# Transformer layer with stick-breaking attention, gated recurrence and gated feed-forward

A Trainium2 kernel in Tile, and a series of changes to it. Each change is traced through the code, then its result is given.

Most float32 matrix operands are split into a high and a low float32r part, and `mm3` adds three matmuls per block in PSUM. The projections, the two mixers, the merge and the first norm run from rotating slots: raw weights in tag `wr`, split weights in tag `w`, activations in tag `g`. The feed-forward then runs as chains of seven products over precombined operands, with gated blocks parked in DRAM `gd` and the residual in `rd`, and hooks after chosen products reload them. The last four blocks of the down projection and the second norm finish the layer. Tile's tracked dependencies order engines and DMAs, the PE takes matmuls in code order inside `tc.manual_schedule`, and `after` adds a few explicit DMA dependencies.

## The inputs

The reference program's inputs, by name, type and shape:

~~~text
x: float32 [1, 1024, 1024]
p: float32 [1, 1, 1024, 256]
lb_logits: float32 [1, 512]
w_in: float32 [1, 1024, 5632]
hg_norm_g: float32 [1, 512]
w_a: float32 [1, 512, 1024]
w_b: float32 [1, 512, 1024]
w_out: float32 [1, 1024, 1024]
ln1_g: float32 [1, 1024]
ln1_b: float32 [1, 1024]
w_up: float32 [1, 1024, 5632]
conv_w: float32 [1, 3, 5632]
conv_b: float32 [1, 5632]
w_down: float32 [1, 2816, 1024]
w_pe: float32 [1, 256, 1024]
w_pg: float32 [1, 1024, 1024]
ln2_g: float32 [1, 1024]
ln2_b: float32 [1, 1024]
~~~

## The kernel

This version passes the check below. Parts that the changes do not touch are left out, as marked.

~~~python
from contextlib import ExitStack
import concourse.bass as bass
import concourse.tile as tile
from concourse import mybir
from concourse._compat import with_exitstack
F32 = mybir.dt.float32
F32R = mybir.dt.float32r
U8 = mybir.dt.uint8
AF = mybir.ActivationFunctionType
ALU = mybir.AluOpType
PSUM = bass.MemoryType.PSUM
P = 128
D = 1024
T = 1024
KB = D // P
NFF = 22
ALPHA = 2.0 ** 0.25
LN_EPS = 1e-5
RMS_EPS = 1e-6
F_FLOOR = 1e-30
NP = 3
NG = 3
NS = 2 * NP * NG
AHEAD = 5
NM = 896
WW = 1.0
TT = 3
LAG = 2
PATTERN = "wwawaw"
@with_exitstack
def layer_kernel(ctx, tc, xT, pT, w_in, w_a, w_b, w_out, w_up, w_dn, w_down, w_pe, w_pg,
                 cols, conv, sbm, hgm, idn, g2r, b2r, outT, outR):
    nc = tc.nc
    cst = ctx.enter_context(tc.tile_pool(name="cst", bufs=1))
    wp = ctx.enter_context(tc.tile_pool(name="wp", bufs=7))
    gp = ctx.enter_context(tc.tile_pool(name="gp", bufs=39))
    dr = ctx.enter_context(tc.tile_pool(name="dr", bufs=1, space=bass.MemoryType.DRAM))
    hp = ctx.enter_context(tc.tile_pool(name="hp", bufs=6))
    sm = ctx.enter_context(tc.tile_pool(name="sm", bufs=4))
    psB = ctx.enter_context(tc.tile_pool(name="psB", bufs=3, space=PSUM))
    psC = ctx.enter_context(tc.tile_pool(name="psC", bufs=1, space=PSUM))
    psA = tc.alloc_tile_pool(name="psA", bufs=3, space=PSUM)
    psD = tc.alloc_tile_pool(name="psD", bufs=1, space=PSUM)
    nz = [3]
    def X(name):
        return gp.tile([P, T], F32R, tag="g", name=name)
    def G(name, dt=F32, shape=None):
        return gp.tile(shape or [P, T], dt, tag="g", name=name)
    def H(name, dt=F32):
        return hp.tile([P, 512], dt, tag="h", name=name)
    def W(name, dt=F32R):
        return wp.tile([P, T], dt, tag="w", name=name)
    def WR(name):
        return wp.tile([P, T], F32, tag="wr", name=name, bufs=4)
    def A(name):
        return psA.tile([P, 512], F32, tag="a", name=name)
    def B(name):
        return psB.tile([P, 512], F32, tag="b", name=name)
    def Z(name):
        nz[0] += 1
        if nz[0] % 4 == 0:
            return psD.tile([P, 512], F32, tag="d", name=name)
        return B(name)
    def C(name):
        return psC.tile([P, 512], F32, tag="c", name=name)
    mm = nc.tensor.matmul
    def split(hi, lo, src):
        nc.scalar.copy(out=hi, in_=src)
        nc.vector.tensor_tensor(out=lo, in0=src, in1=hi.bitcast(F32), op=ALU.subtract)
    def load_w(src, name, view=None):
        raw = WR("wr_" + name)
        nc.sync.dma_start(out=raw, in_=src)
        hi = W("wh_" + name)
        lo = W("wl_" + name)
        nc.scalar.copy(out=hi, in_=raw)
        for c in (slice(0, 512), slice(512, T)):
            nc.vector.tensor_tensor(out=lo[:, c], in0=raw[:, c], in1=hi[:, c].bitcast(F32), op=ALU.subtract)
        return hi, lo
    def mm3(ps, ah, al, bh, bl, start, stop, more=False):
        mm(ps, lhsT=ah, rhs=bh, start=start, stop=False, skip_group_check=more)
        mm(ps, lhsT=ah, rhs=bl, start=False, stop=False, skip_group_check=more)
        return mm(ps, lhsT=al, rhs=bh, start=False, stop=stop, skip_group_check=more)
    def proj(ps, wh, wl, mh, ml, nkb, halves=(0, 1), kb_outer=False):
        if kb_outer:
            order = [(h, k) for k in range(nkb) for h in halves]
        else:
            order = [(h, k) for h in halves for k in range(nkb)]
        for h, k in order:
            c = slice(h * 512, h * 512 + 512)
            o = ps[:, c] if ps.shape[-1] == T else ps
            mm3(o, wh(k), wl(k), mh(k)[:, c], ml(k)[:, c], k == 0, k == nkb - 1)
    def unit_fm(u):
        hi, lo = u
        h3 = hi.rearrange("p (k c) -> p k c", c=P)
        l3 = lo.rearrange("p (k c) -> p k c", c=P)
        return (lambda k: h3[:, k, :]), (lambda k: l3[:, k, :])
    xh, xl = [], []
    wqk = []
    for c, nm in ((16, "q0"), (20, "k0")):
        raw = WR("wr_" + nm)
        hi = W("wh_" + nm)
        lo = W("wl_" + nm)
        wqk.append((w_in[c], raw, hi, lo))
    def load_qk(i, cs):
        src, raw, hi, lo = wqk[i]
        nc.sync.dma_start(out=raw[:, cs], in_=src[:, cs])
        split(hi[:, cs], lo[:, cs], raw[:, cs])
    def load_x(k, cuts):
        xr = G(f"xr{k}")
        xh.append(X(f"xh{k}"))
        xl.append(X(f"xl{k}"))
        for c0, c1 in zip(cuts, cuts[1:]):
            nc.sync.dma_start(out=xr[:, c0:c1], in_=xT[k][:, c0:c1])
            split(xh[k][:, c0:c1], xl[k][:, c0:c1], xr[:, c0:c1])
    load_qk(0, slice(0, 256))
# ... lines 116 to 120 left out
    load_qk(1, slice(256, 1024))
    for k in range(3, KB):
        load_x(k, (0, 1024))
    ident = cst.tile([P, P], F32, name="ident")
    nc.sync.dma_start(out=ident, in_=idn)
    idm = cst.tile([P, 2, P], F32R, name="idm")
    sraw = H("sraw")
    nc.sync.dma_start(out=sraw[:, :P], in_=sbm)
    nc.scalar.copy(out=idm[:, 0, :], in_=ident)
    nc.scalar.copy(out=idm[:, 1, :], in_=sraw[:, :P])
    mhg = cst.tile([P, NM], U8, name="mhg")
    mraw = G("mraw")
    nc.sync.dma_start(out=mraw[:, :NM], in_=hgm)
    nc.vector.tensor_copy(out=mhg, in_=mraw[:, :NM])
    M0 = mhg[:, 0:256]
    M1 = mhg[:, 256:448].rearrange("p (b i) -> p b i", i=3)
    M1D = mhg[:, 448:512]
    MH = mhg[:, 512:NM].rearrange("p (l t) -> p l t", l=3)
    cl = cst.tile([P, 40], F32, name="cl")
    nc.sync.dma_start(out=cl, in_=cols)
    cv = cst.tile([P, 2 * NFF, 4], F32, name="cv")
    nc.sync.dma_start(out=cv, in_=conv)
    g1, b1, g2, b2 = (cl[:, 8 * i:8 * i + 8] for i in range(4))
    gn = cl[:, 32:36]
    lbl = cl[:, 36:40]
    one_d = cst.tile([P, 1], F32, name="one_d")
    nc.vector.memset(one_d, 1.0 / D)
    ones = one_d.to_broadcast([P, P])
    one1 = cst.tile([P, 1], F32, name="one1")
    nc.vector.memset(one1, 1.0)
    mhalf = cst.tile([P, 8], F32, name="mhalf")
    nc.vector.memset(mhalf, -0.5)
    lmax = cst.tile([P, 4], F32, name="lmax")
    nc.vector.tensor_copy(out=lmax, in_=lbl)
    lex = cst.tile([P, 4], F32, name="lex")
    nc.vector.tensor_tensor(out=lex, in0=lbl, in1=lmax, op=ALU.subtract)
    nc.scalar.activation(lex, lex, AF.Exp)
    lsum = cst.tile([P, 4], F32, name="lsum")
    nc.vector.reciprocal(out=lsum, in_=lex)
    lsm = cst.tile([P, 4], F32, name="lsm")
    nc.vector.tensor_tensor(out=lsm, in0=lex, in1=lsum, op=ALU.mult)
    lb = cst.tile([P, 4], F32, name="lb")
    nc.vector.tensor_tensor(out=lb, in0=lsm, in1=lsm, op=ALU.subtract)
    omlb = cst.tile([P, 4], F32, name="omlb")
    nc.vector.tensor_scalar(out=omlb, in0=lb, scalar1=-1.0, scalar2=1.0, op0=ALU.mult, op1=ALU.add)
    XH, XL = (lambda k: xh[k]), (lambda k: xl[k])
    jobs = []
    state = {"job": 0, "chunk": 0, "credit": 0.0}
    CH = 0.65
    def add_fm(c, name, evac):
        job = {"name": name}
        def load():
            job["u"] = load_w(w_in[c], name)
        def part(i, h, ks):
            if h not in job:
                job[h] = A(f"pi_{name}{h}")
            wh, wl = unit_fm(job["u"])
            cs = slice(h * 512, h * 512 + 512)
            for k in ks:
                job["last"] = mm3(job[h], wh(k), wl(k), xh[k][:, cs], xl[k][:, cs], k == 0, k == KB - 1)
        parts = [(h, (k,)) for h in range(2) for k in range(8)]
        job["load"] = load
        job["parts"] = [(lambda i=i, h=h, ks=ks: part(i, h, ks)) for i, (h, ks) in enumerate(parts)]
        def out(h):
            evac(job[h], h, slice(h * 512, h * 512 + 512))
        job["evac"] = {7: lambda: out(0), 15: lambda: out(1)}
        jobs.append(job)
    def add_qk0(units, evacs):
        job = {"name": "k0", "load": lambda: None}
        def part(k):
            for i in range(2):
                wh, wl = unit_fm(units[i])
                for h in range(2):
                    if k == 0:
                        job[i, h] = Z(f"pi_qk{i}{h}")
                    cs = slice(h * 512, h * 512 + 512)
                    mm3(job[i, h], wh(k), wl(k), xh[k][:, cs], xl[k][:, cs], k == 0, k == KB - 1)
        def out():
            for i in range(2):
                for h in range(2):
                    evacs[i](job[i, h], h, slice(h * 512, h * 512 + 512))
        job["parts"] = [lambda k=k: part(k) for k in range(KB)]
        job["evac"] = {KB - 1: out}
        jobs.append(job)
    def add_tm(c, name, evac):
        job = {"name": name}
        def load():
            us = [load_w(w_in[c + i], f"{name}{i}") for i in range(2)]
            job["h"] = [u[0].rearrange("p (k c) -> p k c", c=256) for u in us]
            job["l"] = [u[1].rearrange("p (k c) -> p k c", c=256) for u in us]
        def part(tb, kq):
            if tb % 2 == 0 and kq == 0:
                job["ps"] = A(f"pt_{name}{tb}")
            o = job["ps"][:, (tb % 2) * 256:(tb % 2) * 256 + 256]
            ts = slice(tb * P, tb * P + P)
            for k in (2 * kq, 2 * kq + 1):
                kh = k // 4
                wh, wl = job["h"][kh][:, k % 4, :], job["l"][kh][:, k % 4, :]
                mm(o, lhsT=xh[k][:, ts], rhs=wh, start=k == 0, stop=False)
                mm(o, lhsT=xl[k][:, ts], rhs=wh, start=False, stop=False)
                mm(o, lhsT=xh[k][:, ts], rhs=wl, start=False, stop=k == KB - 1)
        job["load"] = load
        job["parts"] = [(lambda tb=tb, kq=kq: part(tb, kq)) for tb in range(8) for kq in range(4)]
        job["evac"] = {8 * i + 7: (lambda i=i: evac(i, job["ps"])) for i in range(4)}
        jobs.append(job)
    def load_job(i):
        if i < len(jobs) and not jobs[i].get("loaded"):
            jobs[i]["loaded"] = True
            jobs[i]["load"]()
    def chunk():
        i = state["job"]
# ... lines 232 to 246 left out
    def fill(us):
        state["credit"] += us
        while state["credit"] >= CH / 2:
            state["credit"] -= CH
            if not chunk():
                state["credit"] = 0.0
                return
    def need(name):
        job = next(j for j in jobs if j["name"] == name)
        while not job.get("done"):
            chunk()
    def need_parts(name, n):
        i = [x["name"] for x in jobs].index(name)
        while state["job"] < i or (state["job"] == i and state["chunk"] < n):
            chunk()
    def left(until):
        n, i = -state["chunk"], state["job"]
        while i < len(jobs):
            n += len(jobs[i]["parts"])
            if jobs[i]["name"] == until:
                break
            i += 1
        return n * CH
    qk = [None] * 4
    v2 = [None] * 4
    ob = [None] * 4
    def q_out(p):
        def evac(psq, h, c):
            if h == 0:
                qk[p] = (G(f"qsa{p}", F32R), G(f"qsb{p}", F32R))
            qa, qb = qk[p]
            nc.scalar.copy(out=qa[0:64, c], in_=psq[0:64])
            nc.vector.tensor_tensor(out=qa[64:128, c], in0=psq[0:64], in1=qa[0:64, c].bitcast(F32), op=ALU.subtract)
            nc.scalar.copy(out=qb[64:128, c], in_=psq[64:128])
            nc.vector.tensor_tensor(out=qb[0:64, c], in0=psq[64:128], in1=qb[64:128, c].bitcast(F32), op=ALU.subtract)
        return evac
    def k_out(p):
        def evac(psk, h, c):
            if h == 0:
                qk[p] = qk[p] + tuple(G(f"{nm}{p}", F32R) for nm in ("kca", "kcb", "kla", "klb"))
            ka, kb, la, lb_ = qk[p][2:]
            for hi, lo, r, ro in ((ka, la, slice(0, 64), slice(64, 128)), (kb, lb_, slice(64, 128), slice(0, 64))):
                nc.scalar.copy(out=hi[r, c], in_=psk[r])
                nc.vector.tensor_copy(out=hi[ro, c], in_=hi[r, c].bitcast(F32))
                for o in (r, ro):
                    nc.vector.tensor_tensor(out=lo[o, c], in0=psk[r], in1=hi[r, c].bitcast(F32), op=ALU.subtract)
        return evac
    def add_q(p):
        add_fm(16 + p, f"q{p}", q_out(p))
    def add_k(p):
        add_fm(20 + p, f"k{p}", k_out(p))
    def add_vb(half):
        def evac(tp, ps):
            pv = ps.rearrange("p (t h d) -> p t h d", t=2, h=4)
            for i in range(2):
                if tp == 0:
                    v2[2 * half + i] = []
                if tp % 2 == 0:
                    t = G(f"v2_{2 * half + i}{tp}", F32R)
                    v2[2 * half + i].append(t.rearrange("p (t h c) -> p t h c", t=4, h=2))
                dst = v2[2 * half + i][-1][:, 2 * (tp % 2):2 * (tp % 2) + 2]
                src = pv[:, :, 2 * i:2 * i + 2, :]
                nc.scalar.copy(out=dst[:, :, :, 0:64], in_=src)
                nc.vector.tensor_tensor(out=dst[:, :, :, 64:128], in0=src,
                                        in1=dst[:, :, :, 0:64].bitcast(F32), op=ALU.subtract)
        add_tm(24 + 2 * half, f"vb{half}", evac)
    def sb_names(p, hd):
        r = slice(0, 64) if hd == 0 else slice(64, 128)
        ro = slice(64, 128) if hd == 0 else slice(0, 64)
        return r, ro, f"{p}{hd}"
    def sb_weights(p, hd, tb, ws):
# ... lines 318 to 322 left out
        W = (tb + 1) * P
# ... lines 324 to 342 left out
    def sb_apply(p, hd, i, ws):
        r, ro, nm = sb_names(p, hd)
        av = C(f"av{nm}{i}")
        def transposed(b):
# ... lines 347 to 356 left out
            return wh, wl
        def weigh(b, wt, lo):
            for s2 in range(2):
                sb = 2 * b + s2
                wide = s2 == 0 or b < i
                o = slice(0, 256) if wide else slice(P, 256)
                ms = slice(s2 * 256, s2 * 256 + (256 if wide else P))
                mm(av[:, o], lhsT=v2[p][sb // 4][:, sb % 4, hd, :], rhs=wt[:, ms],
                   start=sb == 0 and not lo, stop=b == i and s2 == 1 and lo)
# ... lines 366 to 408 left out
    def add_ia(half):
        def evac(tp, ps):
            if tp == 0:
                va[half] = []
            if tp % 2 == 0:
                va[half].append(G(f"va{half}{tp}").rearrange("p (a b) -> p a b", b=256))
            dst = va[half][-1][:, 2 * (tp % 2):2 * (tp % 2) + 2]
            nc.scalar.copy(out=dst[:, 0], in_=ps[:, 0:256])
            nc.vector.stream_shuffle(dst[:, 1], ps[:, 256:512], [31 - i for i in range(32)])
        add_tm(8 + 2 * half, f"ia{half}", evac)
    def add_ga(half):
        def evac(tp, ps):
            if tp == 0:
                sga[half] = []
            if tp % 2 == 0:
                sga[half].append(G(f"sga{half}{tp}").rearrange("p (a b) -> p a b", b=256))
            dst = sga[half][-1][:, 2 * (tp % 2):2 * (tp % 2) + 2].rearrange("p a b -> p (a b)")
            nc.scalar.activation(dst, ps, AF.Sigmoid)
            nc.vector.tensor_tensor(out=dst, in0=ps, in1=dst, op=ALU.mult)
        add_tm(12 + 2 * half, f"ga{half}", evac)
    hq = [None] * 4
    def add_hq(h):
        def evac_q(psq, i, c):
            if i == 0:
                hq[h] = (G(f"q{h}"),)
            q = hq[h][0]
            nc.scalar.activation(q[:, c], psq, AF.Sigmoid)
            nc.vector.tensor_tensor(out=q[:, c], in0=psq, in1=q[:, c], op=ALU.mult)
# ... lines 437 to 465 left out
    def hg_gen(h):
# ... lines 467 to 584 left out
        for hf in range(2):
# ... lines 586 to 595 left out
            ss = sm.tile([P, 8], F32, tag="ss", name=f"ss{h}{hf}")
            nc.vector.tensor_reduce(out=ss[:, 0:4], in_=sq.rearrange("p (c v) -> p c v", c=4),
                                    axis=mybir.AxisListType.X, op=ALU.add)
            nc.vector.tensor_scalar(out=ss[:, 0:4], in0=ss[:, 0:4], scalar1=1.0 / P, scalar2=RMS_EPS, op0=ALU.mult, op1=ALU.add)
            nc.gpsimd.tensor_tensor(out=ss[:, 4:8], in0=ss[:, 0:4], in1=mhalf[:, 0:4], op=ALU.pow)
# ... lines 601 to 615 left out
    def hgrn():
        for h in range(4):
            need(f"hf{h}")
            need(f"ga{h // 2}")
            rest = 26.2
            for w in hg_gen(h):
                if w:
                    fill(left(("ia1", "ga1", "gb0", "gb3")[h]) * w / max(rest, w))
                    rest -= w
    def split4(src, name):
        hs, ls = [], []
        for k in range(4):
            hs.append(G(f"{name}h{k}", F32R))
            ls.append(G(f"{name}l{k}", F32R))
            split(hs[k], ls[k], src[k])
        return (lambda k: hs[k]), (lambda k: ls[k])
    def yproj(j, u, mh, ml, name, out):
        h4 = u[0].rearrange("p (j k c) -> p j k c", j=2, k=4)
        l4 = u[1].rearrange("p (j k c) -> p j k c", j=2, k=4)
        for h in range(2):
            ps = A(f"{name}{h}")
            proj(ps, lambda k: h4[:, j % 2, k, :], lambda k: l4[:, j % 2, k, :], mh, ml, 4, halves=(h,))
            out(h, slice(h * 512, h * 512 + 512), ps)
    mg = [None] * 8
    def add_gb(j):
        def evac(ps, h, c):
            if h == 0:
                mg[j] = G(f"m{j}")
            nc.scalar.activation(mg[j][:, c], ps, AF.Sigmoid)
        add_fm(36 + j, f"gb{j}", evac)
    def merge_b(j0):
        mh, ml = split4(ob, "ob")
        for j in range(8):
            if j % 2 == 0:
                u = load_w(w_b[j // 2], f"wb{j}")
            def out(h, c, ps):
                nc.vector.tensor_tensor(out=mg[j][:, c], in0=ps, in1=mg[j][:, c], op=ALU.mult)
            yproj(j, u, mh, ml, f"yb{j}", out)
            if j + j0 < 8:
                add_gb(j + j0)
                need(f"gb{j + j0}")
    mgs = [[None, None] for _ in range(8)]
    sga_ = {}
    def gate_a(j):
        def evac(ps, h, c):
            if h == 0:
                sga_[j] = [H(f"sg{j}{i}") for i in range(2)]
            nc.scalar.activation(sga_[j][h], ps, AF.Sigmoid)
        add_fm(28 + j, f"gt{j}", evac)
        need(f"gt{j}")
# ... lines 666 to 673 left out
            def out(h, c, ps):
                t = sga_[j][h]
                mt = G(f"mm{j}{h}", F32R)
                mgs[j][h] = mt
                nc.vector.tensor_tensor(out=t, in0=ps, in1=t, op=ALU.mult)
                nc.vector.tensor_tensor(out=mg[j][:, c], in0=t, in1=mg[j][:, c], op=ALU.add)
                split(mt[:, 0:512], mt[:, 512:1024], mg[j][:, c])
            yproj(j, u, mh, ml, f"ya{j}", out)
    def ln_gen(get, c0, n, emit, name):
# ... lines 683 to 713 left out
        ss = sm.tile([P, 8], F32, tag="ss", name=f"{name}ss")
# ... lines 715 to 731 left out
    for j in range(4):
        add_gb(j)
    with tc.manual_schedule(engines={mybir.EngineType.PE}):
        stick_breaking()
        hgrn()
# ... lines 737 to 739 left out
    def after(dma, inst):
        tc.add_manual_dep(dma.ins, inst.ins.name, mybir.DependencyInfo(mybir.DependencyClass.Sync, mybir.DependencyReason.DATA),
                          reason="buffers of the stage before")
    rt = [G(f"r{j}") for j in range(8)]
    R = lambda j: rt[j]
    gt7 = next(j for j in jobs if j["name"] == "gt7")["last"]
    for j in range(8):
        after(nc.sync.dma_start(out=R(j), in_=xT[j]), gt7)
    def split_form(t, src, n=512):
        split(t[:, 0:n], t[:, n:2 * n], src)
    xf = {}
    def x1_emit(j, cs):
        nc.scalar.activation(R(j)[:, cs], R(j)[:, cs], AF.Identity, bias=b1[:, j:j + 1], scale=g1[:, j:j + 1])
        nm = ("11", "12", "21", "22")[2 * (cs.start // 512) + j // 4]
        xf[nm, j % 4] = X(f"x{nm}{j % 4}")
        split_form(xf[nm, j % 4], R(j)[:, cs])
    def x1_part(k, hf):
        t = xf["12"[hf] + "12"[k // 4], k % 4]
        return t[:, 0:512], t[:, 512:1024]
    def sums(forms, k, a11, a12, a21, a22, name):
        t, u = G(f"{name}t"), G(f"{name}u")
        s1, s2, s3, s4 = t[:, 0:512], t[:, 512:1024], u[:, 0:512], u[:, 512:1024]
        nc.gpsimd.tensor_tensor(out=s1, in0=a21, in1=a22, op=ALU.add)
        nc.vector.tensor_tensor(out=s2, in0=s1, in1=a11, op=ALU.subtract)
        nc.gpsimd.tensor_tensor(out=s3, in0=a11, in1=a21, op=ALU.subtract)
        nc.vector.tensor_tensor(out=s4, in0=a12, in1=s2, op=ALU.subtract)
        for nm, s in (("s2", s2), ("s3", s3), ("s1", s1), ("s4", s4)):
            forms[nm, k] = X(name + nm)
            split_form(forms[nm, k], s)
    def w_out_half(hf, hooks, more=()):
        cs = slice(hf * 512, hf * 512 + 512)
        us = [load_w(w_out[j], f"wo{hf}{j}") for j in range(2)]
        for j in range(8):
            if j < 6:
                us.append(load_w(w_out[j + 2], f"wo{hf}{j + 2}"))
            elif j - 6 < len(more):
                us.append(load_w(*more[j - 6]))
            wh, wl = unit_fm(us[j])
            ps = A(f"wo{hf}{j}")
            for k in range(KB):
                if (j, k) in hooks:
                    hooks[j, k]()
                mt = mgs[k][hf]
                mm3(ps, wh(k), wl(k), mt[:, 0:512], mt[:, 512:1024], k == 0, k == KB - 1)
            nc.vector.scalar_tensor_tensor(out=R(j)[:, cs], in0=R(j)[:, cs], scalar=ALPHA, in1=ps, op0=ALU.mult, op1=ALU.add)
        return us[8:]
    def load_g(src, name):
        raw = WR("wr_" + name)
        nc.sync.dma_start(out=raw, in_=src)
        hi, lo = G("h" + name, F32R), G("l" + name, F32R)
        nc.scalar.copy(out=hi, in_=raw)
        nc.gpsimd.tensor_tensor(out=lo, in0=raw, in1=hi.bitcast(F32), op=ALU.subtract)
        return hi, lo
    pp, pe_u, pl, last_pg = [], [], [], {}
    rd = dr.tile([8, P, T], F32, name="rd")
    gd = dr.tile([NFF, P, T], F32, name="gd")
    def pe_part(j):
        pl.append(G(f"pl{j}"))
        e4 = [t.rearrange("p (j k c) -> p j k c", j=4, k=2) for t in pe_u[j // 4]]
        for hf in range(2):
            pe = B(f"pe{j}{hf}")
            proj(pe, lambda k: e4[0][:, j % 4, k, :], lambda k: e4[1][:, j % 4, k, :],
                 lambda k: pp[k][0], lambda k: pp[k][1], 2, halves=(hf,))
            nc.scalar.copy(out=pl[j][:, hf * 512:hf * 512 + 512], in_=pe)
    def pg_part(j, u, hf):
        cs = slice(hf * 512, hf * 512 + 512)
        ps = psS.tile([P, 512], F32, tag="s", name=f"pg{j}{hf}")
        wh, wl = unit_fm(u)
        for k in range(KB):
            last_pg[j, hf] = mm3(ps, wh(k), wl(k), *x1_part(k, hf), k == 0, k == KB - 1)
        sg = H(f"psg{j}{hf}")
        nc.scalar.activation(sg, ps, AF.Sigmoid)
        nc.vector.tensor_tensor(out=pl[j][:, cs], in0=pl[j][:, cs], in1=sg, op=ALU.mult)
        if hf:
            nc.vector.scalar_tensor_tensor(out=pl[j], in0=R(j), scalar=ALPHA, in1=pl[j], op0=ALU.mult, op1=ALU.add)
            nc.sync.dma_start(out=rd[j], in_=pl[j])
    def x1_sums(k):
        q = lambda j, hf: R(j)[:, hf * 512:hf * 512 + 512]
        sums(xf, k, q(k, 0), q(k + 4, 0), q(k, 1), q(k + 4, 1), f"x{k}")
    with tc.manual_schedule(engines={mybir.EngineType.PE}):
        w_out_half(0, {})
        l0 = ln_gen(R, 0, 512, x1_emit, "l10")
        next(l0)
        step = lambda g: (lambda: next(g, None))
        pre = {(0, 3): step(l0), (3, 2): step(l0), (4, 0): step(l0)}
        for i in range(4):
            src, lst, nm = ((pT[i], pp, f"p{i}") if i < 2 else (w_pe[i - 2], pe_u, f"pe{i}"))
            pre[i + 3, 4] = lambda src=src, lst=lst, nm=nm: lst.append(load_g(src, nm))
        wg = w_out_half(1, pre, ((w_pg[0], "pg0"), (w_pg[1], "pg1")))
        psD.release()
        psA.release()
        psS = tc.alloc_tile_pool(name="psS", bufs=4, space=PSUM, reuse_waits="tile")
        l1 = ln_gen(R, 512, 512, x1_emit, "l11")
        next(l1)
        for j in range(8):
            pe_part(j)
            if j in (1, 6, 7):
                next(l1, None)
        for k in range(4):
            x1_sums(k)
        for j, hf in ((0, 0), (1, 0), (2, 0), (0, 1), (1, 1), (2, 1)) + tuple((j, hf) for j in range(3, 8) for hf in range(2)):
            if hf == 0 and j > 1:
                wg.append(load_w(w_pg[j], f"pg{j}"))
            pg_part(j, wg[j], hf)
    BANK = {1: "a", 6: "a", 5: "a", 3: "a", 2: "b", 7: "e", 4: "e"}
    FORM = {1: "11", 2: "12", 3: "s4", 4: "22", 5: "s1", 6: "s2", 7: "s3"}
    class Chain:
        def __init__(self, name, srcs, n, forms):
            self.name, self.srcs, self.n, self.forms, self.ps, self.w, self.last = name, srcs, n, forms, {}, {}, {}
        def load(self, gate=None):
            n, nm = self.n, self.name
            ra, rb = WR(f"ra{nm}"), WR(f"rb{nm}")
            for t, s in zip((ra, rb), self.srcs):
                d = nc.sync.dma_start(out=t[:, 0:2 * n], in_=s)
                if gate is not None:
                    after(d, gate)
            ta = wp.tile([P, T], F32, tag="ta", name=f"ta{nm}", bufs=1)
            self.raw = {1: ra[:, 0:n], 2: ra[:, n:2 * n], 5: rb[:, 0:n], 3: rb[:, n:2 * n], 6: ta[:, 0:n], 7: ta[:, n:2 * n],
                        4: ra[:, n:2 * n]}
        def form(self, i):
            r, sub = self.raw, lambda o, a, b: nc.gpsimd.tensor_tensor(out=o, in0=a, in1=b, op=ALU.subtract)
            self.w[i] = t = W(f"w{i}{self.name}")
            if i == 2:
                sub(r[7], r[3], r[5])
                sub(r[5], r[5], r[1])
                sub(r[6], r[3], r[5])
            split_form(t, r[i], self.n)
            if i == 6:
                sub(r[4], r[2], r[6])
        def bank(self, c):
            if c not in self.ps:
                self.ps[c] = {"a": lambda n: psS.tile([P, 512], F32, tag="s", name=n), "b": B, "e": C}[c](f"s{c}{self.name}")
            return self.ps[c]
        def prod(self, i):
            ps = self.bank(BANK[i])
            w, n = self.w[i], self.n
            nk = n // P
            for k in range(nk):
                t = self.forms[FORM[i], k]
                self.last[i] = mm3(ps, w[:, k * P:k * P + P], w[:, n + k * P:n + k * P + P], t[:, 0:512], t[:, 512:1024],
                        k == 0 and i in (1, 2, 7), k == nk - 1, i not in (1, 2, 7))
            self.evac(i, ps)
    class Up(Chain):
        def __init__(self, b):
            super().__init__(f"u{b}", (w_up[b], w_up[NFF + b]), 512, xf)
            self.b = b
        def evac(self, i, ps):
            b = self.b
            if i in (1, 6, 7):
                s = H(f"s{i}_{b}")
                setattr(self, f"s{i}", s)
                nc.scalar.copy(out=s, in_=ps)
            elif i == 2:
                self.hv = G(f"hv{b}")
                self.last[2] = nc.vector.tensor_tensor(out=self.hv[:, 0:512], in0=self.s1, in1=ps, op=ALU.add)
            elif i == 5:
                self.hg = G(f"hg{b}")
                nc.vector.tensor_tensor(out=self.hg[:, 512:1024], in0=self.s7, in1=ps, op=ALU.add)
            elif i == 4:
                nc.vector.tensor_tensor(out=self.hv[:, 512:1024], in0=self.s6, in1=ps, op=ALU.add)
                self.val = self.conv(self.hv, b, "v")
            else:
                nc.scalar.copy(out=self.hg[:, 0:512], in_=ps)
                gt = self.conv(self.hg, NFF + b, "g")
                nc.scalar.activation(gt, gt, AF.Gelu_apprx_tanh)
                nc.vector.tensor_tensor(out=gt, in0=gt, in1=self.val, op=ALU.mult)
                nc.sync.dma_start(out=gd[b], in_=gt)
        def conv(self, h, c, nm):
            o = G(f"o{nm}{self.b}")
            nc.scalar.activation(o, h, AF.Identity, bias=cv[:, c, 3:4], scale=cv[:, c, 2:3])
            nc.vector.scalar_tensor_tensor(out=o[:, 1:], in0=h[:, :T - 1], scalar=cv[:, c, 1:2], in1=o[:, 1:], op0=ALU.mult, op1=ALU.add)
            nc.vector.scalar_tensor_tensor(out=o[:, 2:], in0=h[:, :T - 2], scalar=cv[:, c, 0:1], in1=o[:, 2:], op0=ALU.mult, op1=ALU.add)
            return o
    class Down(Chain):
        def __init__(self, g, j, forms):
            src = w_dn[g, j]
            super().__init__(f"d{g}{j}", (src[:, 0:2 * NP * P], src[:, 2 * NP * P:4 * NP * P]), NP * P, forms)
            self.g, self.j = g, j
        def evac(self, i, ps):
            for j, h in {1: ((0, 0),), 6: ((0, 1),), 5: ((4, 1),), 3: ((4, 0),), 2: ((0, 0),), 7: ((4, 1),), 4: ((0, 1),)}[i]:
                r = R(self.j + j)[:, h * 512:h * 512 + 512]
                nc.vector.tensor_tensor(out=r, in0=r, in1=ps, op=ALU.add)
    raws = {}
    def down_raws(g, o, gate):
        for i in range(NP):
            b = 2 * (g * NP + i) + o
            raws[g, i, o] = G(f"gr{b}")
            after(nc.sync.dma_start(out=raws[g, i, o], in_=gd[b]), gate)
    def down_forms(g, forms):
        def put(nm, i, s):
            forms[nm, i] = X(f"g{nm}{g}{i}")
            split_form(forms[nm, i], s)
        lo, hi = slice(0, 512), slice(512, 1024)
        for o, nm in ((0, "11"), (1, "12")):
            for i in range(NP):
                put(nm, i, raws[g, i, o][:, lo])
        for i in range(NP):
            sums(forms, i, raws[g, i, 0][:, lo], raws[g, i, 1][:, lo], raws[g, i, 0][:, hi], raws[g, i, 1][:, hi], f"g{g}{i}")
        for i in range(NP):
            put("22", i, raws[g, i, 1][:, hi])
    def reload(j, gate):
        rt[j] = G(f"rr{j}")
        after(nc.sync.dma_start(out=rt[j], in_=rd[j]), gate)
    forms = [{} for _ in range(NG)]
    ups = [Up(b) for b in range(NFF)]
    downs = [[Down(g, j, forms[g]) for j in range(4)] for g in range(NG)]
    chains = ups + [d for ds in downs for d in ds]
    gs, ds = [], []
    hooks = {(ups[-1], 1): lambda m: (down_raws(0, 0, m), reload(0, m), reload(4, m)),
             (ups[-1], 2): lambda m: (down_raws(0, 1, m), down_forms(0, forms[0]))}
    for j in range(1, 4):
        hooks[downs[0][min(j - 1, 1)], (2, 2, 6)[j - 1]] = lambda m, j=j: (reload(j, m), reload(j + 4, m))
    for g in range(1, NG):
        hooks[downs[g - 1][2], 1] = lambda m, g=g: (down_raws(g, 0, m), down_raws(g, 1, m), down_forms(g, forms[g]))
    def last_blocks(m):
        for i in range(NS, NFF):
            raws = G(f"gr{i}"), G(f"dr{i}")
            for raw, src in zip(raws, (gd[i], w_down[i - NS])):
                after(nc.sync.dma_start(out=raw, in_=src), m)
            for lst, nm, raw in zip((gs, ds), "gd", raws):
                lst.append((X(f"{nm}h{i}"), X(f"{nm}l{i}")))
                split(*lst[-1], raw)
    hooks[downs[-1][1], 1] = last_blocks
    seq = []
    for n in range(len(chains) + 1):
        for m, i in ((n, 1), (n - 1, 5), (n, 2), (n - 1, 4), (n, 6), (n - 1, 3), (n, 7)):
            if 0 <= m < len(chains):
                seq.append((chains[m], i))
    chains[0].load(last_pg[5, 1])
    with tc.manual_schedule(engines={mybir.EngineType.PE}):
        for m in range(-AHEAD, len(seq)):
            if m + AHEAD < len(seq):
                c, i = seq[m + AHEAD]
                c.form(i)
                if i == 1 and c is not chains[-1]:
                    chains[chains.index(c) + 1].load()
            if m >= 0:
                c, i = seq[m]
                c.prod(i)
                if (c, i) in hooks:
                    hooks[c, i](c.last[i])
    psS.release()
    psA2 = ctx.enter_context(tc.tile_pool(name="psA2", bufs=2, space=PSUM, reuse_waits="tile"))
    bs = list(range(NS, NFF))
    Q = 256
    ys = {}
    def y_emit(j, cs, how, cuts):
# ... lines 987 to 996 left out
        if j + 1 in cuts or j == 7:
            nc.sync.dma_start(out=outT[c0:j + 1, :, cs].rearrange("j p c -> p j c"), in_=y[:, :j + 1 - c0, :])
    class Norm:
        def __init__(self, q):
            self.q, self.cs, self.nm = q, slice(q * Q, q * Q + Q), f"l2{q}"
            self.sa, self.sb = X(self.nm + "sa").bitcast(F32), X(self.nm + "sb").bitcast(F32)
        def add(self, j):
            cs, s = self.cs, (self.sa, self.sb)[j % 2]
            if j < 2:
                return
            eng = nc.vector if j >= 6 else nc.gpsimd
            eng.tensor_tensor(out=s[:, :Q], in0=(R(j - 2)[:, cs] if j < 4 else s[:, :Q]), in1=R(j)[:, cs], op=ALU.add)
        def mean(self):
            self.pm = pm = B(self.nm + "pm")
            mm(pm[:, :Q], lhsT=ones, rhs=self.sa[:, :Q], start=True, stop=False)
            mm(pm[:, :Q], lhsT=ones, rhs=self.sb[:, :Q], start=False, stop=True)
# ... lines 1013 to 1030 left out
        def var(self):
            self.pv = pv = B(self.nm + "pv")
            for b in range(Q // P):
                for i, s in enumerate((self.sa, self.sb)):
                    mm(pv[:, b:b + 1], lhsT=s[:, b * P:b * P + P], rhs=one1, start=i == 0, stop=i == 1)
            self.rstd(pv)
        def rstd(self, v):
            nb = Q // P
            self.ss = ss = sm.tile([P, 8], F32, tag="ss", name=self.nm + "ss")
            nc.vector.tensor_scalar(out=ss[:, 0:nb], in0=v[:, 0:nb], scalar1=1.0 / D, scalar2=LN_EPS, op0=ALU.mult, op1=ALU.add)
            nc.gpsimd.tensor_tensor(out=ss[:, 4:4 + nb], in0=ss[:, 0:nb], in1=mhalf[:, 0:nb], op=ALU.pow)
        def spread(self):
            self.pr = pr = C(self.nm + "pr")
            for b in range(Q // P):
                mm(pr[:, b * P:b * P + P], lhsT=self.ss[:, 4 + b:5 + b].to_broadcast([P, P]), rhs=ident, start=True, stop=True)
        def finish(self, how="aaaaaaaa", cuts=(0, 4)):
            for j in range(8):
                r = R(j)[:, self.cs]
                nc.vector.tensor_tensor(out=r, in0=r, in1=self.pr[:, :Q], op=ALU.mult)
                y_emit(j, self.cs, how[j], cuts)
    class Rows:
        def __init__(self, i):
            self.i, self.nm = i, f"rw{i}"
            self.cs = slice(2 * Q + i * P, 2 * Q + i * P + P)
            self.ps = []
            self.st = sm.tile([P, 2, 6], F32, tag="st", name=self.nm + "st", bufs=3)
        def half(self, h):
            ps = (B if self.i % 2 else lambda n: psA2.tile([P, T], F32, tag="a2", name=n)[:, 0:512])(f"{self.nm}{h}")
            self.ps.append(ps)
            fs = slice(h * 512, h * 512 + 512)
            for i in range(len(bs)):
                mm3(ps, gs[i][0][:, self.cs], gs[i][1][:, self.cs], ds[i][0][:, fs], ds[i][1][:, fs],
                    i == 0, i == len(bs) - 1)
                if i == 0:
                    for j in range(4):
                        mm(ps[:, j * P:j * P + P], lhsT=R(4 * h + j)[:, self.cs], rhs=ident, start=False, stop=False)
            nc.vector.bn_stats(out=self.st[:, h, :], in_=ps)
        def finish(self):
            ss = sm.tile([P, 8], F32, tag="ss", name=self.nm + "ss")
            nc.vector.bn_aggr(out=ss[:, 0:2], in_=self.st.rearrange("p h s -> p (h s)"))
            nc.vector.tensor_scalar(out=ss[:, 2:3], in0=ss[:, 1:2], scalar1=LN_EPS, scalar2=None, op0=ALU.add)
            nc.gpsimd.tensor_tensor(out=ss[:, 3:4], in0=ss[:, 2:3], in1=mhalf[:, 0:1], op=ALU.pow)
            y = X(self.nm + "y").bitcast(F32)
# ... lines 1074 to 1081 left out
            for fs in (slice(0, 512), slice(512, 1024)):
                nc.sync.dma_start(out=outR[self.i][:, fs], in_=y[:, fs])
    gb = [X("g2b").bitcast(F32), X("b2b").bitcast(F32)]
    nc.sync.dma_start(out=gb[0], in_=g2r.to_broadcast([P, T]))
    nc.sync.dma_start(out=gb[1], in_=b2r.to_broadcast([P, T]))
    with tc.manual_schedule(engines={mybir.EngineType.PE}):
        old = older = None
        for q in range(2):
            new = Norm(q)
            cs = slice(q * Q, q * Q + Q)
            for j in range(8):
                if j % 2 == 0:
                    t = psA2.tile([P, T], F32, tag="a2", name=f"dl{q}{j}")
                ps = t[:, 512 * (j % 2):512 * (j % 2) + Q]
                js = slice(j * P, j * P + P)
                for i in range(len(bs)):
                    mm3(ps, ds[i][0][:, js], ds[i][1][:, js], gs[i][0][:, cs], gs[i][1][:, cs],
                        i == 0, i == len(bs) - 1)
                if j % 2:
                    for jj, o in ((j - 1, 0), (j, 512)):
                        nc.vector.tensor_tensor(out=R(jj)[:, cs], in0=R(jj)[:, cs], in1=t[:, o:o + Q], op=ALU.add)
                        new.add(jj)
                if old is not None:
                    if j == 1:
                        old.mean()
                        old.centre()
                    elif j == 6:
                        old.var()
                if j == 0 and older is not None:
                    older.spread()
                    older.finish()
# ... lines 1113 to 1131 left out
_SHAPES = dict(outT=(8, 128, 512), outR=(4, 128, 1024))
def _assemble(outT, outR):
    import numpy as np
    y = np.concatenate([np.asarray(outT).reshape(1024, 512).T, np.asarray(outR).reshape(512, 1024)])
    return np.ascontiguousarray(y)[None]
def _consts():
    import numpy as np
    t = np.arange(128)
    sbm = np.where(t[None, :] >= t[:, None], np.float32(-1e30), np.float32(0))
    r = t[:, None]
    m0, m1, m1d, mh = [], [], [], []
    for e in range(2):
        s = r // 32 * 32 + 31 - r % 32 if e else r
        b = np.arange(32)[None, :]
        m2 = np.zeros((128, 32, 3), bool)
        m2[:, :, 0] = s == 4 * b + 1
        m2[:, :, 1:] = ((s == 4 * b) | (s == 4 * b + 1))[:, :, None]
        m0.append(s == (t - t % 2)[None, :])
        m1.append(m2.reshape(128, 96))
        m1d.append(s == 4 * b + 3)
        c = np.arange(64)[None, :]
        mh.append(np.stack([(r // m % 2 == e) & (s // m == 2 * (c // m)) for m in (4, 8, 16)], axis=1))
    hgm = np.concatenate(m0 + m1 + m1d + [np.concatenate(mh, axis=2).reshape(128, 384)], axis=1).astype(np.float32)
    return sbm, hgm, np.eye(128, dtype=np.float32)
def _layout(x, p, lb_logits, w_in, hg_norm_g, w_a, w_b, w_out, ln1_g, ln1_b, w_up, conv_w, conv_b,
# ... lines 1157 to 1159 left out
    def blocks(w):
        k, n = w.shape
        return w.reshape(k // 128, 128, n // 128, 128).transpose(2, 1, 0, 3)
# ... lines 1163 to 1167 left out
    def pair(w, n):
        b = blocks(np.asarray(w)[0])
        j, _, k, c = b.shape
        return ca(b.reshape(j // n, n, 128, k, c).transpose(0, 2, 1, 3, 4).reshape(j // n, 128, n * k * c))
    def col(v, n):
        return np.asarray(v)[0].reshape(n, 128).T
    cols = np.concatenate([col(ln1_g, 8), col(ln1_b, 8), col(ln2_g, 8), col(ln2_b, 8),
                           col(hg_norm_g, 4), col(lb_logits, 4)], axis=1)
    cw = np.asarray(conv_w)[0].reshape(3, 44, 128).transpose(2, 1, 0)
    cb = np.asarray(conv_b)[0].reshape(44, 128).T[:, :, None]
    sbm, hgm, idn = _consts()
    return dict(
# ... lines 1180 to 1182 left out
        w_out=pair(w_out, 1), w_up=pair(w_up, 1),
        w_dn=ca(np.asarray(w_down)[0, :128 * NS].reshape(NG, NP, 2, 128, 2, 4, 128).transpose(0, 5, 3, 4, 2, 1, 6)
                .reshape(NG, 4, 128, 4 * NP * 128)),
        w_down=ca(np.asarray(w_down)[0, 128 * NS:].reshape(22 - NS, 128, 1024)),
# ... lines 1187 to 1189 left out
def kernel(**inputs):
# ... lines 1191 to 1195 left out
    for name, a in _layout(**inputs).items():
        arrays[f"in_{name}"] = a
        args[name] = nc.dram_tensor(f"in_{name}", a.shape, mybir.dt.from_np(a.dtype), kind="ExternalInput").ap()
    for name, shape in _SHAPES.items():
        args[name] = nc.dram_tensor(name, shape, F32, kind="ExternalOutput").ap()
# ... lines 1201 to 1205 left out
~~~

## The check

Each version is built for the chip and then run in the instruction-level simulator with its race detector on. The run must end, and the outputs must be finite and agree with the reference within bounds. A version can fail by a data race (a PSUM bank conflict among them), a semaphore race, a deadlock, NaN or inf, wrong values, a read of memory that it has not written, or a refusal by the build. The simulator fills memory that was never written with NaN and refuses most reads of bytes that still belong to an earlier tile. Tile gives a tile its slot at its first write; tiles of one tag take their slots in the order in which the code first writes them, while other ready work may be reordered; a deadlock over slots is found when the kernel is built.

## Change 1, to the kernel above

~~~diff
--- before.py
+++ after.py
@@ -850,9 +850,7 @@
             n, nm = self.n, self.name
             ra, rb = WR(f"ra{nm}"), WR(f"rb{nm}")
             for t, s in zip((ra, rb), self.srcs):
-                d = nc.sync.dma_start(out=t[:, 0:2 * n], in_=s)
-                if gate is not None:
-                    after(d, gate)
+                nc.sync.dma_start(out=t[:, 0:2 * n], in_=s)
             ta = wp.tile([P, T], F32, tag="ta", name=f"ta{nm}", bufs=1)
             self.raw = {1: ra[:, 0:n], 2: ra[:, n:2 * n], 5: rb[:, 0:n], 3: rb[:, n:2 * n], 6: ta[:, 0:n], 7: ta[:, n:2 * n],
                         4: ra[:, n:2 * n]}
~~~

The change makes `Chain.load` ignore its `gate` argument, so the DMAs into `rau0` and `rbu0` lose their manual dependency on `last_pg[5, 1]`. Two things are to be checked: whether the `wr` slots of `rau0` and `rbu0` come free without waiting on work that itself needs the first chain, and whether the dependencies that Tile tracks alone order these DMAs after the last reads of those slots.

`rau0` and `rbu0` are first written after `wr_pg7`, so tag `wr` with `bufs=4` must give back two earlier raws. A raw is read by `nc.scalar.copy(out=hi, in_=raw)` and two vector subtractions, which fill `hi` and `lo` in tag `w`. Those `w` slots come free as the `pg_part` products of earlier units finish. All these products stand before the first chain on the PE, and they read `x1_part` and `wg`, never `rau0`. The slots therefore come free from earlier work alone.

A slot passes on only after every accessor of its old tile, so the copy and both subtractions end before the DMA may overwrite the raw. The Trainium skill's page "DMA: Bandwidth & Descriptors" puts such a wait on the issuing sequencer, before dispatch. The source `w_up` is an input that no instruction writes, and `form` reads `ra` and `rb` behind the DMA by a tracked dependency. The gate named a matmul, which reads tag `w` and never `wr`, so dropping it removes no needed order.

Verdict: it passes the check.

Result: the version passed the check.

## Change 2, on top of change 1

~~~diff
--- before.py
+++ after.py
@@ -51,7 +51,7 @@
     def W(name, dt=F32R):
         return wp.tile([P, T], dt, tag="w", name=name)
     def WR(name):
-        return wp.tile([P, T], F32, tag="wr", name=name, bufs=4)
+        return wp.tile([P, T], F32, tag="wr", name=name, bufs=5)
     def A(name):
         return psA.tile([P, 512], F32, tag="a", name=name)
     def B(name):
@@ -790,7 +790,7 @@
         nc.scalar.copy(out=hi, in_=raw)
         nc.gpsimd.tensor_tensor(out=lo, in0=raw, in1=hi.bitcast(F32), op=ALU.subtract)
         return hi, lo
-    pp, pe_u, pl, last_pg = [], [], [], {}
+    pp, pe_u, pl = [], [], []
     rd = dr.tile([8, P, T], F32, name="rd")
     gd = dr.tile([NFF, P, T], F32, name="gd")
     def pe_part(j):
@@ -806,7 +806,7 @@
         ps = psS.tile([P, 512], F32, tag="s", name=f"pg{j}{hf}")
         wh, wl = unit_fm(u)
         for k in range(KB):
-            last_pg[j, hf] = mm3(ps, wh(k), wl(k), *x1_part(k, hf), k == 0, k == KB - 1)
+            mm3(ps, wh(k), wl(k), *x1_part(k, hf), k == 0, k == KB - 1)
         sg = H(f"psg{j}{hf}")
         nc.scalar.activation(sg, ps, AF.Sigmoid)
         nc.vector.tensor_tensor(out=pl[j][:, cs], in0=pl[j][:, cs], in1=sg, op=ALU.mult)
@@ -846,12 +846,12 @@
     class Chain:
         def __init__(self, name, srcs, n, forms):
             self.name, self.srcs, self.n, self.forms, self.ps, self.w, self.last = name, srcs, n, forms, {}, {}, {}
-        def load(self, gate=None):
+        def load(self):
             n, nm = self.n, self.name
             ra, rb = WR(f"ra{nm}"), WR(f"rb{nm}")
             for t, s in zip((ra, rb), self.srcs):
                 nc.sync.dma_start(out=t[:, 0:2 * n], in_=s)
-            ta = wp.tile([P, T], F32, tag="ta", name=f"ta{nm}", bufs=1)
+            ta = WR(f"ta{nm}")
             self.raw = {1: ra[:, 0:n], 2: ra[:, n:2 * n], 5: rb[:, 0:n], 3: rb[:, n:2 * n], 6: ta[:, 0:n], 7: ta[:, n:2 * n],
                         4: ra[:, n:2 * n]}
         def form(self, i):
@@ -874,8 +874,9 @@
             nk = n // P
             for k in range(nk):
                 t = self.forms[FORM[i], k]
-                self.last[i] = mm3(ps, w[:, k * P:k * P + P], w[:, n + k * P:n + k * P + P], t[:, 0:512], t[:, 512:1024],
-                        k == 0 and i in (1, 2, 7), k == nk - 1, i not in (1, 2, 7))
+                m = mm3(ps, w[:, k * P:k * P + P], w[:, n + k * P:n + k * P + P], t[:, 0:512], t[:, 512:1024],
+                        k == 0 and i in (1, 2, 7), k == nk - 1)
+            self.last[i] = m
             self.evac(i, ps)
     class Up(Chain):
         def __init__(self, b):
@@ -889,7 +890,7 @@
                 nc.scalar.copy(out=s, in_=ps)
             elif i == 2:
                 self.hv = G(f"hv{b}")
-                self.last[2] = nc.vector.tensor_tensor(out=self.hv[:, 0:512], in0=self.s1, in1=ps, op=ALU.add)
+                nc.vector.tensor_tensor(out=self.hv[:, 0:512], in0=self.s1, in1=ps, op=ALU.add)
             elif i == 5:
                 self.hg = G(f"hg{b}")
                 nc.vector.tensor_tensor(out=self.hg[:, 512:1024], in0=self.s7, in1=ps, op=ALU.add)
@@ -917,24 +918,24 @@
             for j, h in {1: ((0, 0),), 6: ((0, 1),), 5: ((4, 1),), 3: ((4, 0),), 2: ((0, 0),), 7: ((4, 1),), 4: ((0, 1),)}[i]:
                 r = R(self.j + j)[:, h * 512:h * 512 + 512]
                 nc.vector.tensor_tensor(out=r, in0=r, in1=ps, op=ALU.add)
-    raws = {}
-    def down_raws(g, o, gate):
-        for i in range(NP):
-            b = 2 * (g * NP + i) + o
-            raws[g, i, o] = G(f"gr{b}")
-            after(nc.sync.dma_start(out=raws[g, i, o], in_=gd[b]), gate)
-    def down_forms(g, forms):
+    def down_forms(g, forms, gate):
+        raws = {}
+        for o in range(2):
+            for i in range(NP):
+                b = 2 * (g * NP + i) + o
+                raws[i, o] = G(f"gr{b}")
+                after(nc.sync.dma_start(out=raws[i, o], in_=gd[b]), gate)
         def put(nm, i, s):
             forms[nm, i] = X(f"g{nm}{g}{i}")
             split_form(forms[nm, i], s)
         lo, hi = slice(0, 512), slice(512, 1024)
         for o, nm in ((0, "11"), (1, "12")):
             for i in range(NP):
-                put(nm, i, raws[g, i, o][:, lo])
+                put(nm, i, raws[i, o][:, lo])
         for i in range(NP):
-            sums(forms, i, raws[g, i, 0][:, lo], raws[g, i, 1][:, lo], raws[g, i, 0][:, hi], raws[g, i, 1][:, hi], f"g{g}{i}")
+            sums(forms, i, raws[i, 0][:, lo], raws[i, 1][:, lo], raws[i, 0][:, hi], raws[i, 1][:, hi], f"g{g}{i}")
         for i in range(NP):
-            put("22", i, raws[g, i, 1][:, hi])
+            put("22", i, raws[i, 1][:, hi])
     def reload(j, gate):
         rt[j] = G(f"rr{j}")
         after(nc.sync.dma_start(out=rt[j], in_=rd[j]), gate)
@@ -943,12 +944,11 @@
     downs = [[Down(g, j, forms[g]) for j in range(4)] for g in range(NG)]
     chains = ups + [d for ds in downs for d in ds]
     gs, ds = [], []
-    hooks = {(ups[-1], 1): lambda m: (down_raws(0, 0, m), reload(0, m), reload(4, m)),
-             (ups[-1], 2): lambda m: (down_raws(0, 1, m), down_forms(0, forms[0]))}
+    hooks = {(ups[-1], 1): lambda m: (down_forms(0, forms[0], m), reload(0, m), reload(4, m))}
     for j in range(1, 4):
-        hooks[downs[0][min(j - 1, 1)], (2, 2, 6)[j - 1]] = lambda m, j=j: (reload(j, m), reload(j + 4, m))
+        hooks[downs[0][j - 1], 1] = lambda m, j=j: (reload(j, m), reload(j + 4, m))
     for g in range(1, NG):
-        hooks[downs[g - 1][2], 1] = lambda m, g=g: (down_raws(g, 0, m), down_raws(g, 1, m), down_forms(g, forms[g]))
+        hooks[downs[g - 1][2], 1] = lambda m, g=g: down_forms(g, forms[g], m)
     def last_blocks(m):
         for i in range(NS, NFF):
             raws = G(f"gr{i}"), G(f"dr{i}")
@@ -963,7 +963,7 @@
         for m, i in ((n, 1), (n - 1, 5), (n, 2), (n - 1, 4), (n, 6), (n - 1, 3), (n, 7)):
             if 0 <= m < len(chains):
                 seq.append((chains[m], i))
-    chains[0].load(last_pg[5, 1])
+    chains[0].load()
     with tc.manual_schedule(engines={mybir.EngineType.PE}):
         for m in range(-AHEAD, len(seq)):
             if m + AHEAD < len(seq):
~~~

The change moves `ta` into tag `wr` with five slots, merges `down_raws` into `down_forms`, moves the reload hooks, and drops the unused gate and the `more` argument in `prod`. Two things are to be checked: whether every key written into `hooks` is distinct, so that all reloads and `down_forms` calls run, and whether products 3 to 6 may accumulate into their stopped banks without `skip_group_check`.

The loop over `j` writes `hooks[downs[0][j - 1], 1]`, and `j = 3` gives the key `(downs[0][2], 1)`. The loop over `g` writes that key again for `g = 1`, so `reload(3, m)` and `reload(7, m)` are lost. That fault concerns values and shows only in a run. Without `more`, `start` and `stop` keep their values. The Trainium skill's page "PSUM — Partial Sum Buffer" says `last_mm` leaves the written bits set, so on the chip products 3 to 6 still add; whether the simulator takes them without `skip_group_check` is left open here.

Slots are settled earlier, when the kernel is built. Chain 2 loads after `form(1)` of chain 1, and `ta` is first written in `form(2)`. Tag `wr` thus runs `rau0`, `rbu0`, `rau1`, `rbu1`, `tau0`, `rau2`, `rbu2`, `tau1`. Five slots are full at `tau0`. `form(7)` and `form(4)` of chain 0 release `tau0` and `rau0`; `rau2` and `rbu2` take those slots.

`tau1` now needs `rbu0`, last read by `form(3)` of chain 0. That form writes `w3u0`, behind `w6u1` in tag `w`, and `w6u1` reads `tau1`. The other four holders wait for still later forms.

Verdict: it deadlocks.

Result: the version deadlocked.

~~~text
DeadlockException: Deadlock detected!
Tile tau1_8442 (needed by I-8483, InstTensorTensor from kernel.py::858) is waiting for a slot of tag 'wr' of pool 'wp' (bufs=5); all of that tag's slots are held by rau1_8438, rau2_8459, rbu0_8429, rbu1_8439, rbu2_8460.
If the tiles on a line above must be live at the same time, raise bufs= for their tag or give some of them another tag.
  line 1199, in kernel: with tile.TileContext(nc) as tc:
~~~

## Change 3, to the kernel above

~~~diff
--- before.py
+++ after.py
@@ -32,7 +32,7 @@
                  cols, conv, sbm, hgm, idn, g2r, b2r, outT, outR):
     nc = tc.nc
     cst = ctx.enter_context(tc.tile_pool(name="cst", bufs=1))
-    wp = ctx.enter_context(tc.tile_pool(name="wp", bufs=7))
+    wp = ctx.enter_context(tc.tile_pool(name="wp", bufs=6))
     gp = ctx.enter_context(tc.tile_pool(name="gp", bufs=39))
     dr = ctx.enter_context(tc.tile_pool(name="dr", bufs=1, space=bass.MemoryType.DRAM))
     hp = ctx.enter_context(tc.tile_pool(name="hp", bufs=6))
@@ -51,7 +51,7 @@
     def W(name, dt=F32R):
         return wp.tile([P, T], dt, tag="w", name=name)
     def WR(name):
-        return wp.tile([P, T], F32, tag="wr", name=name, bufs=4)
+        return wp.tile([P, T], F32, tag="wr", name=name, bufs=5)
     def A(name):
         return psA.tile([P, 512], F32, tag="a", name=name)
     def B(name):
~~~

The change takes one slot from the default count of pool `wp`, which tag `w` uses, and gives one more to tag `wr`. Two things are to be checked: whether six `w` slots hold the halves of `pg0`, `pg1` and `pg2` until their `hf = 1` products have run, and whether the forms made `AHEAD` products early fit beside the one that `prod` is reading.

`wg` starts with `pg0` and `pg1`, four `w` tiles, and the load before `(2, 0)` adds `pg2`: six tiles. The products from `(0, 0)` to `(2, 1)` read these six, and the code loads no other unit among them. `pg3` is loaded next, and its halves take the slots that `(0, 1)` lets go. The PE reaches `(0, 1)` without `pg3`, so six slots suffice. `w_out_half` likewise keeps units `j`, `j + 1` and `j + 2`, six tiles. Each printed job before that reads at most four `w` tiles (`add_tm`, or `q0` with `k0`), which also fit.

With `AHEAD = 5`, `c.form(i)` for `seq[m + AHEAD]` is called before `c.prod(i)` for `seq[m]`. A form writes one `w` tile, with both halves in `2 * n` columns. The tiles of `seq[m]` to `seq[m + 5]` are six, for six slots. The newest takes the slot of `seq[m - 1]`, whose matmuls stand earlier on the PE and need nothing from it.

The fifth `wr` slot only lets a raw arrive sooner, and `ta` keeps its own. Pool `wp` still has 6 + 5 + 1 = 12 tiles of 4 KiB per partition, as 7 + 4 + 1 gave.

Verdict: it passes the check.

Result: the version passed the check.

## Change 4, to the kernel above

~~~diff
--- before.py
+++ after.py
@@ -948,7 +948,7 @@
     hooks = {(ups[-1], 1): lambda m: (down_raws(0, 0, m), reload(0, m), reload(4, m)),
              (ups[-1], 2): lambda m: (down_raws(0, 1, m), down_forms(0, forms[0]))}
     for j in range(1, 4):
-        hooks[downs[0][min(j - 1, 1)], (2, 2, 6)[j - 1]] = lambda m, j=j: (reload(j, m), reload(j + 4, m))
+        hooks[downs[0][j - 1], 1] = lambda m, j=j: (reload(j, m), reload(j + 4, m))
     for g in range(1, NG):
         hooks[downs[g - 1][2], 1] = lambda m, g=g: (down_raws(g, 0, m), down_raws(g, 1, m), down_forms(g, forms[g]))
     def last_blocks(m):
@@ -965,7 +965,7 @@
         for m, i in ((n, 1), (n - 1, 5), (n, 2), (n - 1, 4), (n, 6), (n - 1, 3), (n, 7)):
             if 0 <= m < len(chains):
                 seq.append((chains[m], i))
-    chains[0].load(last_pg[5, 1])
+    chains[0].load()
     with tc.manual_schedule(engines={mybir.EngineType.PE}):
         for m in range(-AHEAD, len(seq)):
             if m + AHEAD < len(seq):
~~~

The change hangs the reloads for `j` from 1 to 3 on product 1 of `downs[0][j - 1]`, and calls `chains[0].load()` without its gate. Two things are to be checked: whether each of these keys in `hooks` stays distinct from those that the loop over `g` assigns, so that every reload runs, and whether `rau0` and `rbu0` get `wr` slots safely without the dependency on `last_pg[5, 1]`.

The loop over `j` assigns `hooks[downs[0][j - 1], 1]`, so `j = 3` uses the key `(downs[0][2], 1)`. The loop over `g` runs next and assigns `hooks[downs[g - 1][2], 1]`, which for `g = 1` is the same key. The dictionary keeps the later entry, so `reload(3, m)` and `reload(7, m)` never run, and `rt[3]` and `rt[7]` remain `r3` and `r7`.

Those are written, live tiles, so no read is refused. They hold what `x1_emit` left, the first norm's output, while `rd[3]` and `rd[7]` hold that output times `ALPHA` (about 1.19) plus the gated `pl` term. `downs[g][3]` adds its products to the wrong base for 256 of 1024 features, and the second norm takes its statistics over them.

At the other place, `gate` is `None` and `after` is skipped. `rau0` and `rbu0` follow `wr_pg7` in tag `wr`; each takes a slot once the scalar copy and both vector subtractions of an older raw are done, and that work waits for no product of a chain. That place holds, but features 384 to 511 and 896 to 1023 lose the `ALPHA` factor and the `pl` term.

Verdict: it gives wrong values.

Result: the version gave wrong values.

~~~text
output 0 (1, 1024, 1024): relative error 7.653e-02 (under 2e-2 is asked for); farthest at (0, 328, 480): -17.897579193115234 for -25.119306564331055
~~~
